# A change to a kernel

A Trainium2 kernel in Tile. Each change is traced through the code before it is run; then its result is given, and at the end why.

## The inputs

From the reference program:

~~~python
D_MODEL = 1024
BATCH = 1
SEQ = 1024
DEPTH = 2
GRID_W = 64
CTX_LEN = 256
A_WIDTH = D_MODEL // 4
A_GROUPS = 4
A_GDIM = A_WIDTH // A_GROUPS
CHUNK = 128
B_HEAD_DIM = 64
B_HEADS = (D_MODEL // 2) // B_HEAD_DIM
B_KV_HEADS = B_HEADS // 4
B_WIDTH = B_HEADS * B_HEAD_DIM
WINDOW = 128
BLOCK = 128
C_V_DIM = 64
C_QK_DIM = C_V_DIM // 2
C_HEADS = (D_MODEL // 4) // C_V_DIM
C_WIDTH = C_HEADS * C_V_DIM
Q_BLOCK = 128
MIX_WIDTH = A_WIDTH + B_WIDTH + C_WIDTH
PROJ_SIZES = (2 * A_WIDTH, B_WIDTH, B_KV_HEADS * B_HEAD_DIM, B_KV_HEADS * B_HEAD_DIM,
              C_HEADS * 2 * C_QK_DIM, C_HEADS * 2 * C_QK_DIM, C_WIDTH)
PROJ_WIDTH = sum(PROJ_SIZES)
D_FF = 256 * ((8 * D_MODEL // 3 + 255) // 256)
CONV_W = 3
ROPE_BASE = 10000.0
EPS = 1e-6
kernel_name = 'hybrid_parallel_heads_diffusion_trunk'
_drawn_inputs = setup_inputs
def setup_inputs(seed: int = 0) -> dict:
    key = jax.random.key(seed)
    ks = jax.random.split(key, 24)
    nrm = jax.random.normal
    f32 = jnp.float32
    L = DEPTH
    D = D_MODEL
    return {
        'x': nrm(ks[0], (BATCH, SEQ, D), f32),
        'c': nrm(ks[1], (BATCH, D), f32),
        'ctx': nrm(ks[2], (BATCH, CTX_LEN, D), f32),
        'c_ctx': nrm(ks[3], (D,), f32),
        'w_ada': nrm(ks[4], (L, D, 6 * D), f32) * (0.25 * D ** -0.5),
        'b_ada': nrm(ks[5], (L, 6 * D), f32) * 0.01,
        'norm1_g': 1.0 + 0.02 * nrm(ks[6], (L, D), f32),
        'norm2_g': 1.0 + 0.02 * nrm(ks[7], (L, D), f32),
        'w_in': nrm(ks[8], (L, D, PROJ_WIDTH), f32) * D ** -0.5,
        'a_ws': nrm(ks[9], (L, A_GROUPS, CHUNK, CHUNK), f32) * CHUNK ** -0.5,
        'a_bs': 1.0 + 0.02 * nrm(ks[10], (L, A_GROUPS, CHUNK), f32),
        'b_qnorm': 1.0 + 0.02 * nrm(ks[11], (L, B_HEAD_DIM), f32),
        'b_knorm': 1.0 + 0.02 * nrm(ks[12], (L, B_HEAD_DIM), f32),
        'b_sink': 0.5 * nrm(ks[13], (L, B_HEADS), f32),
        'c_qnorm': 1.0 + 0.02 * nrm(ks[14], (L, C_QK_DIM), f32),
        'c_knorm': 1.0 + 0.02 * nrm(ks[15], (L, C_QK_DIM), f32),
        'c_lam': 0.1 * nrm(ks[16], (L, 4, C_QK_DIM), f32),
        'c_subln': 1.0 + 0.02 * nrm(ks[17], (L, C_V_DIM), f32),
        'w_out': nrm(ks[18], (L, MIX_WIDTH, D), f32) * MIX_WIDTH ** -0.5,
        'w_up': nrm(ks[19], (L, D, 2 * D_FF), f32) * D ** -0.5,
        'conv_w': nrm(ks[20], (L, CONV_W, 1, 2 * D_FF), f32) * CONV_W ** -0.5,
        'conv_b': 0.01 * nrm(ks[21], (L, 2 * D_FF), f32),
        'w_down': nrm(ks[22], (L, D_FF, D), f32) * D_FF ** -0.5,
    }
def setup_inputs(seed=0):
    import zlib
    import numpy as np
    out = dict(_drawn_inputs(seed))
    spreads = {}
    factors = {'ctx': 3.442,
     'c_ctx': 2.785,
     'b_ada': 4.085,
     'norm1_g': 8.0,
     'norm2_g': 8.0,
     'a_bs': 8.0,
     'b_qnorm': 8.0,
     'b_knorm': 8.0,
     'b_sink': 8.0,
     'c_qnorm': 8.0,
     'c_knorm': 8.0,
     'c_lam': 8.0,
     'c_subln': 64.0,
     'conv_b': 8.0}
    for name, (base, spread) in spreads.items():
        noise = np.random.default_rng([zlib.crc32(name.encode()), seed]).standard_normal(out[name].shape)
        drawn = base * np.exp(spread * noise) if base else spread * noise
        out[name] = __import__('jax').numpy.asarray(drawn.astype(out[name].dtype))
    for name, factor in factors.items():
        out[name] = (out[name] * factor).astype(out[name].dtype)
    return out
~~~

## The kernel

This version passes the check below. Parts that the changes do not touch are left out, as marked.

~~~python
import math
from contextlib import ExitStack
import numpy as np
import concourse.bass as bass
import concourse.tile as tile
from concourse import mybir
from concourse._compat import with_exitstack
F32 = mybir.dt.float32
F32R = mybir.dt.float32r
BF16 = mybir.dt.bfloat16
AF = mybir.ActivationFunctionType
ALU = mybir.AluOpType
AX = mybir.AxisListType
PSUM = bass.MemoryType.PSUM
DRAM = bass.MemoryType.DRAM
HK = (16, 13, 20, 12)
WD = ("dppp", "pdpd", "dppp", "dddd")
NE = ("pd", "d", "pd", "pd", "p")
AD = "mmmmd"
AN = "am"
NF = (4, 4, 4, 4, 3, 3)
NH = (14, 20)
P = 128
D = 1024
KT = D // P
SEQ = 1024
LC = 256
NT = SEQ + LC
NLT = SEQ // P
DEPTH = 2
DFF = 2816
NFF = DFF // P
EPS = 1e-6
NEG = -1.0e30
CK, BK, CQ, BQ = 0, 256, 384, 640
NQK = 1152
KEYS = {"ck": (CK, 256, 32), "bk": (BK, 128, 64), "cq": (CQ, 256, 32), "bq": (BQ, 512, 64)}
TERMS = ((0, 0), (0, 1), (1, 0))
@with_exitstack
def trunk(ctx: ExitStack, tc: tile.TileContext, a: dict):
    nc = tc.nc
    act, dve, pool, pe, sp = nc.scalar, nc.vector, nc.gpsimd, nc.tensor, nc.sync
    def mkpool(name, bufs, side="left", space=None):
        kw = {"space": space} if space is not None else {}
        return tc.alloc_tile_pool(name=name, bufs=bufs, side=side, reuse_waits="tile", **kw)
    const = ctx.enter_context(tc.tile_pool(name="const", bufs=1))
    dram = ctx.enter_context(tc.tile_pool(name="dram", bufs=1, space=DRAM))
    wr = ctx.enter_context(tc.tile_pool(name="wr", bufs=3))
    ws = ctx.enter_context(tc.tile_pool(name="ws", bufs=3))
    sm = ctx.enter_context(tc.tile_pool(name="sm", bufs=4))
    cst = const.tile([P, 2 * P + 8], F32, name="cst")
    sp.dma_start(out=cst, in_=a["k_const"])
# ... lines 53 to 55 left out
    cbf = const.tile([P, 3 * P], BF16, name="cbf")
    ident_bf, mask_l, mask_u = cbf[:, 0:P], cbf[:, P:2 * P], cbf[:, 2 * P:3 * P]
    NR = 42
    cols = const.tile([P, NR], F32, name="cols")
    bcol = const.tile([P, DEPTH, 48], F32, name="bcol")
    mods = const.tile([P, DEPTH, 48, 2], F32, name="mods")
    amod = const.tile([P, DEPTH, 2, KT, 2], F32, name="amod")
    cw = const.tile([P, DEPTH, 4, 2 * NFF], F32, name="cw")
    bsh = const.tile([P, DEPTH, 4], F32, name="bsh")
    sg = const.tile([P, DEPTH], F32, name="sg")
    nsink = const.tile([P, DEPTH, 8], F32, name="nsink")
    nlam = const.tile([P, DEPTH], F32, name="nlam")
    cpad = const.tile([P, KT, 32], F32, name="cpad")
    four = const.tile([P, 32], F32, name="four")
    st = {"wd": 0}
    wb = {"zs": 4, "sq": 3, "kn": 3, "st": 2}
    xh = const.tile([P, KT], F32, name="xh")
    hal = const.tile([P, 2, KT, 2], F32R, name="hal")
    x_s = dram.tile([P, KT, NT], F32, name="x_s")
    qk_s = {(L, cb): dram.tile([2, n, NT], F32, name=f"qk_s{cb}{L}") for L in range(DEPTH)
            for cb, n in ((3, 256), (2, 384), (1, 512))}
    vb_s = [dram.tile([P, NT // P, P], F32, name=f"vb_s{L}") for L in range(DEPTH)]
    vc_s = [dram.tile([P, 4, NT // P, 64], F32, name=f"vc_s{L}") for L in range(DEPTH)]
    o_s = [dram.tile([2, D, NT], F32, name=f"o_s{L}") for L in range(DEPTH)]
    tab_s = {(L, k): dram.tile([NT, 2, KEYS[k][2]], F32, name=f"tab_{k}{L}") for L in range(DEPTH) for k in KEYS}
    E_ = {'p': pool, 'd': dve}
    def bcast_row(ap1, n):
        return ap1.rearrange("(o n) -> o n", o=1).to_broadcast([P, n])
    def sub(eng, lo, src, hi):
        eng.tensor_tensor(out=lo, in0=src, in1=hi.bitcast(F32), op=ALU.subtract)
    def wunit(src, nk, ncol, ws=ws, eng=pool):
        raw = wr.tile([P, nk, ncol], F32, tag="raw", name="raw")
        sp.dma_start(out=raw, in_=src.rearrange("(k p) c -> p k c", p=P))
        hl = ws.tile([P, 2, nk, ncol], F32R, tag="ws", name="wsp")
        act.activation(out=hl[:, 0], in_=raw, func=AF.Copy)
        if eng is pool and nk * ncol > 512:
            for k in range(nk):
                sub(eng, hl[:, 1, k], raw[:, k], hl[:, 0, k])
        else:
            sub(eng, hl[:, 1], raw, hl[:, 0])
        return hl
    def mm3(ps, w, h, nk, stat_w=True, first=True, last=True):
        for k in range(nk):
            for q, (i, j) in enumerate(TERMS):
                s = first and k == 0 and q == 0
                e = last and k == nk - 1 and q == 2
                if stat_w:
                    pe.matmul(ps, w(i, k), h(j, k), start=s, stop=e)
                else:
                    pe.matmul(ps, h(i, k), w(j, k), start=s, stop=e)
    def mod_chunk(L, ch, mkps, mkpt, ev, mkraw):
        ps = mkps()
        for c in range(2):
            for kth in range(2):
                raw = mkraw()
                c0 = ch * 512 + c * 256
                sp.dma_start(out=raw, in_=a["w_ada"][L, kth * 512:kth * 512 + 512, c0:c0 + 256]
                             .rearrange("(k p) c -> p k c", p=P))
                for j in range(4):
                    pe.matmul(ps[32 * j:32 * j + 32, c * 256:c * 256 + 256], cpad[:, 4 * kth + j, :], raw[:, j, :],
                              start=(kth == 0), stop=(kth == 1))
        dve.tensor_copy(ev, ps)
        pt = mkpt()
        for c in range(4):
            pe.transpose(pt[:, c * P:c * P + P], ev[:, c * P:c * P + P], ident)
        md = mods[:, L, ch * 4:ch * 4 + 4, :]
        dve.tensor_reduce(out=md, in_=pt.rearrange("p (c j s) -> p c s j", j=4, s=32)[:, :, 0:2, :], axis=AX.X,
                          op=ALU.add)
        dve.tensor_tensor(out=md, in0=md, in1=bcol[:, L, ch * 4:ch * 4 + 4].unsqueeze(2).to_broadcast([P, 4, 2]),
                          op=ALU.add)
    def mod_wide(L, ch, ns, mkraw, mkacc, mktr):
        acc = [mkacc() for _ in range(ns)]
        for j in range(4):
            raw = mkraw()
            sp.dma_start(out=raw, in_=a["w_ada"][L, j * 256:j * 256 + 256, ch * 512:ch * 512 + 512]
                         .rearrange("(k p) c -> p k c", p=P))
            for k in range(2):
# ... lines 133 to 139 left out
        for s in range(ns):
            tr = mktr()
            dve.transpose(tr, acc[s])
            dve.tensor_reduce(out=st["modr"][:, :, ch, :, s].rearrange("p b m -> p m b"),
                              in_=tr.rearrange("p (m b j) -> p m b j", b=4, j=32), axis=AX.X, op=ALU.add)
    def mod_sum(L, c0, c1, ns, mkps):
        ps = mkps()
        n = (c1 - c0) * 4 * ns
        for b in range(4):
            pe.matmul(ps[32 * b:32 * b + 32, 0:n], four, st["modr"][:, b, c0:c1, :, 0:ns].rearrange("p c m s -> p (c m) s"),
                      start=True, stop=True)
        dve.tensor_tensor(out=mods[:, L, 4 * c0:4 * c1, 0:ns], in0=ps[:, 0:n].rearrange("p (c s) -> p c s", s=ns),
                          in1=bcol[:, L, 4 * c0:4 * c1].unsqueeze(2).to_broadcast([P, 4 * (c1 - c0), ns]), op=ALU.add)
    def mod_scale(L, which):
        g = cols[:, 16 * L + 8 * which:16 * L + 8 * which + 8]
        c0 = 8 + 24 * which
        for s in range(2 - L * which):
            dve.scalar_tensor_tensor(out=amod[:, L, which, :, s], in0=mods[:, L, c0:c0 + 8, s], scalar=1.0,
                                     in1=g, op0=ALU.add, op1=ALU.mult)
    def norm_tile(L, which, src, s, hi, lo, mkps, mkbig, f=None, ss=None, eng=pool, add='a'):
        ms = sm.tile([P, 2], F32, tag="nms", name="nms")
        if ss is None:
            sq = mkbig()
            act.activation(out=sq, in_=src, func=AF.Square)
            red = sm.tile([P, P], F32, tag="red", name="red", bufs=1)
            dve.tensor_reduce(out=red, in_=sq.rearrange("p k t -> p t k"), axis=AX.X, op=ALU.add)
            ps = mkps()
            pe.transpose(ps[:, 0:P], red, ident)
            ss = ms[:, 0:1]
            dve.tensor_reduce(out=ss, in_=ps[:, 0:P], axis=AX.X, op=ALU.add)
        dve.tensor_scalar(out=ms[:, 1:2], in0=ss, scalar1=1.0 / D, scalar2=EPS, op0=ALU.mult, op1=ALU.add)
        rs = sm.tile([P, 1], F32, tag="nrs", name="nrs")
        pool.tensor_tensor(out=rs, in0=ms[:, 1:2], in1=mhalf[:, 0:1], op=ALU.pow)
        dg = sm.tile([P, P], F32, tag="dg", name="dg", bufs=2)
        dve.tensor_scalar(out=dg, in0=ident, scalar1=rs, scalar2=None, op0=ALU.mult)
        bc = mkps()
        pe.matmul(bc[:, 0:P], ones, dg, start=True, stop=True)
        f = mkbig() if f is None else f
        dve.tensor_tensor(out=f, in0=src, in1=bc[:, 0:P].unsqueeze(1).to_broadcast([P, KT, P]), op=ALU.mult)
        for k in range(KT):
            sc, sh = amod[:, L, which, k, s:s + 1], mods[:, L, 24 * which + k, s:s + 1]
            if add == 'd' or (add == 'm' and k % 2):
                dve.tensor_scalar(out=f[:, k], in0=f[:, k], scalar1=sc, scalar2=sh, op0=ALU.mult, op1=ALU.add)
            else:
                act.activation(out=f[:, k], in_=f[:, k], func=AF.Identity, scale=sc, bias=sh)
        act.activation(out=hi, in_=f, func=AF.Copy)
        sub(eng, lo, f, hi)
    def setup_c(ini, ips):
        cc = ini.tile([16, P], F32, name="cc")
        sp.dma_start(out=cc[0:8], in_=a["c"][0].rearrange("(k p) -> k p", p=P))
        sp.dma_start(out=cc[8:16], in_=a["c_ctx"].rearrange("(k p) -> k p", p=P))
        pr = ips()
        pe.transpose(pr[:, :16], cc, ident[:16, :16])
        th = ini.tile([P, 2, 16], F32, name="th")
        dve.tensor_copy(th[:, 0], pr[:, :16])
        act.activation(out=th[:, 1], in_=th[:, 0], func=AF.Tanh, scale=0.5)
        dve.scalar_tensor_tensor(out=th[:, 1], in0=th[:, 1], scalar=1.0, in1=th[:, 0], op0=ALU.add, op1=ALU.mult)
        dve.memset(cpad, 0.0)
        dve.tensor_reduce(out=four, in_=ident.rearrange("p (a i) -> p i a", i=32), axis=AX.X, op=ALU.add)
        for s in range(2):
            dve.tensor_scalar(out=cpad[:, :, s], in0=th[:, 1, 8 * s:8 * s + 8], scalar1=0.5, scalar2=None,
                              op0=ALU.mult)
        brow = ini.tile([96, P], F32, name="brow")
        sp.dma_start(out=brow, in_=a["b_ada"].rearrange("l (m p) -> (l m) p", p=P))
        pb = ips()
        pe.transpose(pb[:, :96], brow, ident[:96, :96])
        dve.tensor_copy(bcol, pb[:, :96].rearrange("p (l m) -> p l m", l=2))
    def setup(ini, ips):
        rows = ini.tile([NR, P], F32, name="rows")
        for L in range(DEPTH):
            sp.dma_start(out=rows[16 * L:16 * L + 8], in_=a["norm1_g"][L].rearrange("(k p) -> k p", p=P))
            sp.dma_start(out=rows[16 * L + 8:16 * L + 16], in_=a["norm2_g"][L].rearrange("(k p) -> k p", p=P))
            sp.dma_start(out=rows[32 + 4 * L:36 + 4 * L], in_=a["a_bs"][L])
            for h in range(2):
                sp.dma_start(out=rows[40 + L:41 + L, 64 * h:64 * h + 64], in_=a["c_subln"][L:L + 1, :])
        pr = ips()
        pe.transpose(pr[:, :NR], rows, ident[:NR, :NR])
        dve.tensor_copy(cols, pr[:, :NR])
    def load_wst(L, p, tag, mkp):
        wsr = p.tile([P, 512], F32, tag=tag, name="wsr", bufs=wb["zs"])
        sp.dma_start(out=wsr.rearrange("p (g q) -> p g q", g=4), in_=a["a_ws"][L].rearrange("g p q -> p g q"))
        pw = mkp()
        for g in range(4):
            pe.transpose(pw[:, g * P:g * P + P], wsr[:, g * P:g * P + P], ident)
        wst = st["wst"] = p.tile([P, 4, P], F32, tag="wst", name="wst", bufs=1)
        dve.tensor_copy(wst, pw.rearrange("p (g q) -> p g q", g=4))
    def setup2(ini, L, mkp):
        if L == 0:
            mk = ini.tile([P, 3 * P], F32, name="mk")
            sp.dma_start(out=mk, in_=a["k_mask"])
            dve.tensor_copy(cbf, mk)
            dve.tensor_scalar(out=bsh, in0=cols[:, 32:40].rearrange("p (l g) -> p l g", l=2), scalar1=0.5,
                              scalar2=None, op0=ALU.mult)
        for nm, d in (("c", 32), ("b", 64)):
            base = ini.tile([P, 2, NT // P, d], F32, tag=f"base{nm}", name="tbase")
            sp.dma_start(out=base, in_=a[f"k_rope_{nm}"].rearrange("(i p) c d -> p c i d", p=P))
            for w in "kq":
                gt = ini.tile([P, 2, d], F32, tag="gt", name="gt", bufs=2)
                sp.dma_start(out=gt[:, 0], in_=bcast_row(a[f"{nm}_{w}norm"][L], d))
                if w == "q":
                    dve.tensor_scalar(out=gt[:, 0], in0=gt[:, 0], scalar1=float(d) ** -0.5, scalar2=None,
                                      op0=ALU.mult)
                gg = gt.rearrange("p c (a b f) -> p c a b f", a=2, b=2)
                for b in range(2):
                    dve.tensor_copy(gg[:, 1, :, b, :], gg[:, 0, :, 1 - b, :])
                tb = ini.tile([P, 2, NT // P, d], F32, tag="tb", name="tb")
                for c in range(2):
                    E_["dp"[L]].tensor_tensor(out=tb[:, c], in0=base[:, c],
                                       in1=gt[:, c].unsqueeze(1).to_broadcast([P, NT // P, d]), op=ALU.mult)
                for c in range(2):
                    sp.dma_start(out=tab_s[L, nm + w][:, c].rearrange("(i p) d -> p i d", p=P), in_=tb[:, c])
        li = 0.8 - 0.6 * math.exp(-0.3 * L)
        dve.tensor_scalar(out=sg[:, L:L + 1], in0=cols[:, 40 + L:41 + L], scalar1=1.0 - li, scalar2=None,
                          op0=ALU.mult)
        snk = ini.tile([P, 8], F32, tag="snk", name="snk")
        sp.dma_start(out=snk, in_=bcast_row(a["b_sink"][L], 8))
        dve.tensor_scalar(out=nsink[:, L, :], in0=snk, scalar1=-1.0, scalar2=None, op0=ALU.mult)
        lp = ini.tile([P, 4, 32], F32, tag="lp", name="lp")
        sp.dma_start(out=lp, in_=bcast_row(a["c_lam"][L].rearrange("m d -> (m d)"), 128)
                     .rearrange("p (m d) -> p m d", m=4))
        pd = ini.tile([P, 2, 32], F32, tag="pd", name="pd")
        dve.tensor_tensor(out=pd, in0=lp[:, 0:4:2, :], in1=lp[:, 1:4:2, :], op=ALU.mult)
        sd = ini.tile([P, 2], F32, tag="sd", name="sd")
        dve.tensor_reduce(out=sd, in_=pd, axis=AX.X, op=ALU.add)
        act.activation(out=sd, in_=sd, func=AF.Exp)
        dve.scalar_tensor_tensor(out=nlam[:, L:L + 1], in0=sd[:, 1:2], scalar=-li, in1=sd[:, 0:1],
                                 op0=ALU.add, op1=ALU.subtract)
        cr = ini.tile([2 * NFF, 4, P], F32, tag="cr", name="cr")
        for j in range(3):
            sp.dma_start(out=cr[:, j, :], in_=a["conv_w"][L, j, 0].rearrange("(f p) -> f p", p=P))
        sp.dma_start(out=cr[:, 3, :], in_=a["conv_b"][L].rearrange("(f p) -> f p", p=P))
        pc = mkp()
        for j in range(4):
            pe.transpose(pc[:, j * 44:j * 44 + 44], cr[:, j, :], ident[:44, :44])
        dve.tensor_copy(cw[:, L], pc[:, :176].rearrange("p (j f) -> p j f", j=4))
        dve.tensor_scalar(out=cw[:, L, :, NFF:], in0=cw[:, L, :, NFF:], scalar1=0.5, scalar2=None, op0=ALU.mult)
    def load_x(i, wk, mkps):
        src = a["x"][0, i * P:i * P + P, :] if i < NLT else a["ctx"][0, (i - NLT) * P:(i - NLT) * P + P, :]
        xin = wk.tile([P, D], F32, tag="xin", name="xin")
        sp.dma_start(out=xin, in_=src)
        xc = wk.tile([P, KT, P], F32, tag="xc", name="xc", bufs=3)
        sq = wk.tile([P, D], F32, tag="nb", name="nb")
        ss = sm.tile([P, 1], F32, tag="xss", name="xss")
        act.activation(out=sq, in_=xin, func=AF.Square, accum_out=ss)
        for g in range(2):
            px = mkps()
            for k in range(4):
                kk = 4 * g + k
                pe.transpose(px[:, k * P:k * P + P], xin[:, kk * P:kk * P + P], ident)
            if g:
                dve.tensor_copy(xc[:, 4:8], px.rearrange("p (k t) -> p k t", k=4))
            else:
                act.activation(out=xc[:, 0:4], in_=px.rearrange("p (k t) -> p k t", k=4), func=AF.Copy)
        sp.dma_start(out=x_s[:, :, i * P:i * P + P], in_=xc)
        return xc, ss
    def reload_x(i, wk):
        xc = wk.tile([P, KT, P], F32, tag="xc", name="xc", bufs=1)
        sp.dma_start(out=xc, in_=x_s[:, :, i * P:i * P + P])
        return xc
    def rms_rope(L, zap, key, ti, wk, kn):
        _, n, d = KEYS[key]
        ns = n // d
        tb = wk.tile([P, 2, 64], F32, tag="tab", name="tab", bufs=2)
        sp.dma_start(out=tb[:, :, :d], in_=tab_s[L, key][ti * P:ti * P + P])
        sq = wk.tile([P, 512], F32, tag="sq", name="sq", bufs=wb["sq"])
        act.activation(out=sq[:, :n], in_=zap, func=AF.Square)
        ss = sm.tile([P, 2, 8], F32, tag="ss", name="ss")
# ... lines 307 to 309 left out
        rs = sm.tile([P, 8], F32, tag="rs", name="rs")
# ... lines 311 to 313 left out
        r2 = wk.tile([P, 512], F32, tag="sq", name="r2", bufs=wb["sq"])
# ... lines 315 to 324 left out
    def to_scratch(src, nct, wk, mkps, store):
        tp = mkps()
        for c in range(nct):
            pe.transpose(tp[:, c * P:c * P + P], src[:, c * P:c * P + P], ident)
        st = wk.tile([P, 2 * 512], F32R, tag="st", name="st", bufs=wb["st"])
        n = nct * P
        act.activation(out=st[:, 0:n], in_=tp[:, :n], func=AF.Copy)
        sub(dve, st[:, n:2 * n], tp[:, :n], st[:, 0:n])
        store(st[:, 0:2 * n].bitcast(F32).rearrange("p (h c t) -> p h c t", h=2, t=P))
    def to_qk(src, nct, L, cb, ti, wk, mkps):
        dst = qk_s[L, cb][:, 0:nct * P, ti * P:ti * P + P]
        def store(st):
            if nct * P == qk_s[L, cb].shape[1]:
                sp.dma_start(out=dst.rearrange("h (c p) t -> p (h c) t", p=P), in_=st.rearrange("p h c t -> p (h c) t"))
            else:
                sp.dma_start(out=dst.rearrange("h p t -> p h t"), in_=st[:, :, 0])
        to_scratch(src, nct, wk, mkps, store)
    def inproj_w(L, cb, wx):
        return [wunit(a["w_in"][L, u * 256:u * 256 + 256, cb * 512:cb * 512 + 512], 2, 512, wx if u == 3 else ws,
                      eng=E_[WD[st["wd"]][u]]) for u in range(4)]
    def inproj(L, cb, tiles, hts, wk, wx, mkz, mkps, ws_=None):
        last = L == DEPTH - 1
        ws_ = ws_ or inproj_w(L, cb, wx)
        for i in tiles:
# ... lines 349 to 352 left out
            zs = wk.tile([P, 512], F32, tag="zs", name="zs", bufs=wb["zs"])
# ... lines 354 to 357 left out
            if cb == 3:
                sp.dma_start(out=vc_s[L][:, :, i, :], in_=z[:, 256:512].rearrange("p (n d) -> p n d", d=64))
                ko = wk.tile([P, 512], F32, tag="kn", name="ko", bufs=wb["kn"])
                rms_rope(L, z[:, 0:256], "ck", i, wk, ko[:, 0:256])
                to_qk(ko, 2, L, 3, i, wk, mkps)
            elif cb == 2:
                sp.dma_start(out=vb_s[L][:, i, :], in_=z[:, 128:256])
                ko = wk.tile([P, 512], F32, tag="kn", name="ko", bufs=wb["kn"])
# ... lines 366 to 371 left out
            elif cb == 1:
                ko = wk.tile([P, 512], F32, tag="kn", name="kn", bufs=wb["kn"])
                rms_rope(L, z, "bq", i, wk, ko)
                to_qk(ko, 4, L, 1, i, wk, mkps)
            else:
                x2 = wk.tile([P, 512], F32, tag="sq", name="x2", bufs=wb["sq"])
# ... lines 378 to 383 left out
                sv_ = wk.tile([P, 512], F32, tag="kn", name="sv_", bufs=wb["kn"])
                act.activation(out=sv_[:, :256], in_=g[:, 256:512], func=AF.Square)
                ss = sm.tile([P, 2, 8], F32, tag="ss", name="ss")
# ... lines 387 to 390 left out
                rs = sm.tile([P, 8], F32, tag="rs", name="rs")
# ... lines 392 to 404 left out
                def store(st):
                    for h in range(2):
                        sp.dma_start(out=o_s[L][h, 0:256, i * P:i * P + P].rearrange("(c p) t -> p c t", p=P),
                                     in_=st[:, h])
                to_scratch(g, 2, wk, mkps, store)
        return ws_
    EW, KB = 642, 3
    def negmax(neg, s_ap, init, acc):
        dve.tensor_scalar(out=neg, in0=s_ap, scalar1=-1.0, scalar2=init, op0=ALU.mult, op1=ALU.min, accum_out=acc)
    def attend(units):
        units[0][0]()
        for i, (_, scores) in enumerate(units):
            if i + 1 < len(units):
                units[i + 1][0]()
            scores()
    def units_b(L, tiles, at, mkS, mkT, mkO):
# ... lines 421 to 430 left out
        def unit(g):
            u = {}
            def load():
                if g == 0:
                    V = both["V"] = at.tile([P, 6, P], F32, tag="V", name="Vb", bufs=1)
                    if nwt:
                        sp.dma_start(out=V[:, 0:nwt], in_=vb_s[L][:, w0:w1])
                    sp.dma_start(out=V[:, nwt:nwt + 2], in_=vb_s[L][:, NLT:NLT + 2])
                K = u["K"] = [at.tile([P, NT], F32R, tag="K", name="Kb", bufs=KB) for _ in range(2)]
                twice = lambda ap: ap.unsqueeze(1).to_broadcast([64, 2, ap.shape[-1]])
                for h in range(2):
                    src = qk_s[L, 2][h, 64 * g:64 * g + 64]
                    if nwt:
                        sp.dma_start(out=K[h][:, 0:cc].bitcast(F32), in_=twice(src[:, w0 * P:w1 * P]))
                    sp.dma_start(out=K[h][:, cc:cc + LC].bitcast(F32), in_=twice(src[:, SEQ:NT]))
                qp = at.tile([P, 4, 2 * P], F32R, tag="q", name="qb", bufs=1)
                t0 = tiles[0] * P
                for gg in range(4):
                    r0 = 256 * g + 64 * gg
                    sp.dma_start(out=qp[:, gg, 0:nq * P].bitcast(F32),
                                 in_=qk_s[L, 1][:, r0:r0 + 64, t0:t0 + nq * P].rearrange("h d t -> d h t"))
                u["q"] = [qp[:, :, ti * P:ti * P + P] for ti in range(nq)]
            def scores():
                K, q = u["K"], u["q"]
                u["dg"] = dgs = [at.tile([P, 4, P], F32, tag="dgb", name="dgb", bufs=2) for _ in tiles]
                lss = [sm.tile([P, 4], F32, tag="ls", name="ls") for _ in tiles]
                for hp in range(2):
                    pp = []
                    for ti, n in enumerate(tiles):
# ... lines 460 to 463 left out
                        pb = at.tile([P, 2, EW], F32, tag="e", name="pb", bufs=4)
# ... lines 465 to 467 left out
                        for j in range(2):
                            hd = 4 * g + 2 * hp + j
                            dve.tensor_copy(pb[:, j, nk:nk + 1], nsink[:, L, hd:hd + 1])
                            nms.append(sm.tile([P, 2], F32, tag="nm", name="nm"))
                        for j in range(2 if nw else 0):
                            hd = 4 * g + 2 * hp + j
                            lhs = q[ti][:, 2 * hp + j, :]
                            S = mkS()
# ... lines 476 to 483 left out
                        S = mkS()
# ... lines 485 to 503 left out
            def outputs(hp, pp):
                V = both["V"]
# ... lines 506 to 509 left out
                for kk in range(max(len(x_[1]) for x_ in info) + 1):
                    tis = [ti for ti in range(nq) if kk < len(info[ti][1])]
                    new = None
                    if tis:
# ... lines 514 to 518 left out
                        PT = at.tile([P, 512], F32, tag="PT", name="PT", bufs=3)
# ... lines 520 to 538 left out
                ob = at.tile([P, 512], F32, tag="PT", name="ob", bufs=3)
                act.activation(out=ob[:np_], in_=po[:np_], func=AF.Copy)
                dve.tensor_tensor(out=ob[:np_], in0=bc[:np_], in1=ob[:np_], op=ALU.mult)
                st = [at.tile([P, 512], F32R, tag="PT", name="stb", bufs=3) for _ in range(2)]
# ... lines 543 to 551 left out
    def units_c(L, hd, groups, at, mkS, mkT, mkO):
# ... lines 553 to 557 left out
        def unit(gi, tiles):
            nq = len(tiles)
            u = {}
            def load():
                if gi == 0:
                    K = head["K"] = [at.tile([P, NT], F32R, tag="K", name="Kc", bufs=KB) for _ in range(2)]
                    for m in range(2):
                        r0 = hd * 64 + 32 * m
                        for r in range(2):
                            sp.dma_start(out=K[m][64 * r:64 * r + 64, :nk].bitcast(F32),
                                         in_=qk_s[L, 3][:, r0:r0 + 32, k0:NT].rearrange("h d t -> d h t"))
                    V = head["V"] = at.tile([P, NT // P, 64], F32, tag="V", name="Vc", bufs=1)
                    sp.dma_start(out=V[:, :nkt], in_=vc_s[L][:, hd, k0 // P:])
                q = u["q"] = at.tile([P, 2, 2 * P], F32R, tag="qc", name="qc", bufs=2)
                t0 = tiles[0] * P
                for m in range(2):
                    r0 = 128 + hd * 64 + 32 * m
                    for r in range(2):
                        src = qk_s[L, 2][r, r0:r0 + 32, t0:t0 + nq * P]
                        sp.dma_start(out=q[64 * r:64 * r + 64, m, :nq * P].bitcast(F32),
                                     in_=src.unsqueeze(1).to_broadcast([32, 2, nq * P]))
            def scores():
                K, q = head["K"], u["q"]
                l1 = u["l1"] = sm.tile([P, 2, 2], F32, tag="l1", name="l1")
                Ps = []
                for ti in range(nq):
                    es = []
                    for m in range(2):
                        nm = sm.tile([P, 3], F32, tag="nmc", name="nmc")
                        e = at.tile([P, 2 * EW], F32, tag="e", name="ec", bufs=4)
                        acc = 3.0e38
                        for c, o in enumerate(range(0, nk, 512)):
                            w_ = min(512, nk - o)
                            S = mkS()
# ... lines 592 to 597 left out
                    rho = sm.tile([P, 2], F32, tag="rho", name="rho")
# ... lines 599 to 605 left out
            def outputs(Ps):
                V = head["V"]
# ... lines 608 to 610 left out
                def pv():
                    q0 = ready.pop(0)
                    nb = min(4, nkt - q0)
                    for b in range(nb):
                        for ti in range(nq):
                            pe.matmul(po[64 * ti:64 * ti + 64, 0:P], V[:, q0 + b, :],
                                      PTs[q0, ti][:, b * P:b * P + P],
                                      start=(q0 + b == 0), stop=(q0 + b == nkt - 1))
                    return nb * 233.0
                for q0, ti in todo:
# ... lines 621 to 624 left out
                    PT = PTs[q0, ti] = at.tile([P, 512], F32, tag="PT", name="PT", bufs=3)
# ... lines 626 to 633 left out
                on = at.tile([P, P], F32, tag="on", name="on")
                act.activation(out=on[:nr], in_=po[:nr, 0:P], func=AF.Copy)
                tail(on)
            def tail(on):
# ... lines 638 to 641 left out
                oq = at.tile([P, P], F32, tag="on", name="oq")
                act.activation(out=oq[:, :nr], in_=tq[:, :nr], func=AF.Copy)
                tq = oq
                o2 = at.tile([P, P], F32, tag="on", name="o2")
                act.activation(out=o2[:, :nr], in_=tq[:, :nr], func=AF.Square)
                ss = sm.tile([P, 2], F32, tag="css", name="css")
                dve.tensor_reduce(out=ss[:, :nq], in_=o2[:, :nr].rearrange("p (s d) -> p s d", d=64), axis=AX.X,
                                  op=ALU.add)
                rl = sm.tile([P, 2], F32, tag="rl", name="rl")
# ... lines 651 to 655 left out
                rs = sm.tile([P, 2], F32, tag="crs", name="crs")
                pool.tensor_tensor(out=rs[:, :nq], in0=ss[:, :nq], in1=mhalf[:, :nq], op=ALU.pow)
                dve.tensor_tensor(out=rs[:, :nq], in0=rs[:, :nq], in1=rl[:, :nq], op=ALU.mult)
                o3 = at.tile([P, P], F32, tag="on", name="o3")
# ... lines 660 to 664 left out
                st = at.tile([P, 2, P], F32R, tag="stc", name="stc", bufs=1)
# ... lines 666 to 673 left out
        return [unit(gi, t) for gi, t in enumerate(groups)]
    def attn_b(L, tiles, at, mkS, mkT, mkO):
        attend(units_b(L, tiles, at, mkS, mkT, mkO))
    def attn_c(L, hd, groups, at, mkS, mkT, mkO):
        attend(units_c(L, hd, groups, at, mkS, mkT, mkO))
    def prep_loads(L, G, p):
        wd = G["W"]
        xg = p.tile([P, KT, wd], F32, tag="xg", name="xg", bufs=1)
        oT = p.tile([P, 2, KT, wd], F32R, tag="h", name="oT", bufs=1)
        def load(k):
            for (xc, n, pieces) in G["op"]:
                for (tok, o, m, s) in pieces:
                    for h in range(2):
                        sp.dma_start(out=oT[:, h, k:k + 2, xc + o:xc + o + m].bitcast(F32),
                                     in_=o_s[L][h, k * P:k * P + 2 * P, tok:tok + m].rearrange("(c p) t -> p c t", p=P))
        return xg, oT, [lambda k=k: load(k) for k in range(0, KT, 2)]
    def prep(L, G, p, mp, pl=None):
# ... lines 691 to 696 left out
        for (xc, n, pieces) in G["op"]:
# ... lines 698 to 706 left out
        hT = p.tile([P, 2, KT, wd], F32R, tag="h", name="h2", bufs=1)
        if G["xh"]:
            dve.tensor_copy(hT[:, :, :, 0:2], hal.bitcast(F32))
        big = lambda: mp.tile([P, KT, P], F32, name="nb", tag="nb", bufs=2)
        for i, (xc, hc, s) in enumerate(G["norm"]):
            norm_tile(L, 1, xg[:, :, xc:xc + P], s, hT[:, 0, :, hc:hc + P], hT[:, 1, :, hc:hc + P], mkU, big,
                      add=AN[L])
        def halo():
            if G["halo"] is not None:
                hc, xc = G["halo"]
                dve.tensor_copy(hal, hT[:, :, :, hc:hc + 2].bitcast(F32))
                dve.tensor_copy(xh, xg[:, :, xc])
        return xg, hT, halo
    GB = 5
    def mlp(L, G, xg, hT, halo, mp, hook=lambda f: None):
# ... lines 722 to 727 left out
        WM = N + (N & 1)
        def up(f):
            t2 = []
            for half in range(2):
# ... lines 732 to 735 left out
                t = mp.tile([P, N + (N & 1)], F32, tag=f"t{half}", name="t")
# ... lines 737 to 751 left out
            th = mp.tile([P, N + (N & 1)], F32, tag="th", name="th", bufs=1)
# ... lines 753 to 755 left out
            g = mp.tile([P, 2, WM], F32R, tag="g", name="g", bufs=GB)
# ... lines 757 to 784 left out
    def finish(L, G, xg, mp):
# ... lines 786 to 790 left out
        for (tok, xc, n) in G["out"]:
            for o in range(0, n, P):
                m = min(P, n - o)
                ot = mp.tile([P, KT, P], F32, name="ot", tag="nb", bufs=2)
# ... lines 795 to 823 left out
    A1 = [[(2, 3), (4, 5)], [(6, 7)]]
    psA = mkpool("psA", 1, "right", PSUM)
    psS = mkpool("psS", 3, "right", PSUM)
    psT = mkpool("psT", 1, "right", PSUM)
    psD = mkpool("psD", 2, "left", PSUM)
    mkS = lambda: psS.tile([P, 512], F32, tag="S", name="S")
    mkT = lambda: psT.tile([P, 512], F32, tag="T", name="T", bufs=2)
    mkU = lambda: psT.tile([P, 512], F32, tag="T", name="U", bufs=2)
    mkO = lambda: psA.tile([P, 512], F32, tag="O", name="O")
    zc = [0, False]
    def mkz():
        zc[0] += 1
        if zc[1] and zc[0] % 2:
            return psS.tile([P, 512], F32, tag="S", name="zS")
        return psD.tile([P, 512], F32, tag="z", name="z")
    def wide(on):
        zc[1] = on
    def norms(L, tiles, hts, hp, nwk, mk, at=None, pre=None, eng='p', add='a'):
        if at is not None:
            big = lambda: at.tile([P, 2 * EW], F32, tag="e", name="nb", bufs=4)[:, :D].rearrange(
                "p (k t) -> p k t", t=P)
        else:
            big = lambda: nwk.tile([P, KT, P], F32, tag="nb", name="nb", bufs=2 - L)
        def load(i):
            if L == 0:
                return load_x(i, nwk, mk)
            if at is None:
                return reload_x(i, nwk), None
            xc = big()
            sp.dma_start(out=xc, in_=x_s[:, :, i * P:i * P + P])
            return xc, None
        ahead = 1 - L
        q = pre or [load(i) for i in tiles[:ahead]]
        ahead = max(ahead, len(q))
        for n, i in enumerate(tiles):
            q += [load(j) for j in tiles[n + ahead:n + ahead + 1]]
            xc, ss = q[n]
            h = hp.tile([P, 2, KT, P], F32R, tag="h", name="h")
            norm_tile(L, 0, xc, int(i >= NLT), h[:, 0], h[:, 1], mk, big, xc, ss, E_[eng[n % len(eng)]], add[n % len(add)])
            hts[i] = h
    nwk = mkpool("nwk0", 2, "left")
    ini2 = mkpool("ini2", 1, "left")
    ini = mkpool("ini", 1, "right")
    setup_c(ini, mkU)
    def modwide(L, ch, ns, p):
        mod_wide(L, ch, ns, lambda: p.tile([P, 2, 512], F32, tag="mraw", name="mraw", bufs=3),
                 lambda: p.tile([P, 512], F32, tag="mev", name="mev", bufs=2),
                 lambda: p.tile([P, 512], F32, tag="mtr", name="mtr"))
    def modset(L, chs, evp, evt, rawp, rawt, rawb, mkps, mkpt):
        for ch in chs:
            mod_chunk(L, ch, mkps, mkpt, evp.tile([P, 512], F32, tag=evt, name="mev", bufs=wb.get(evt, 1)),
                      lambda: rawp.tile([P, 4, 256], F32, tag=rawt, name="mraw", bufs=rawb))
    modset(0, (2,), ini, "mev", ini, "mraw", 16, mkz, mkU)
    pre = [load_x(i, nwk, mkT) for i in (8, 9)]
    modset(0, (3, 0, 1), ini, "mev", ini, "mraw", 16, mkz, mkU)
    setup(ini, mkU)
    mod_scale(0, 0)
    ini.release()
    hp = mkpool("h0", 8, "right")
    wk = mkpool("wk0", 2, "right")
    wx = mkpool("wx0", 1, "right")
    hts = {}
    def ipset(L, tiles, cbs, wk_=None, wx_=None, w=None):
        for cb in cbs:
            wl = inproj(L, cb, tiles, hts, wk_ or wk, wx_ or wx, mkz, mkU, w)
            w = None
        return wl
    al, be = (8, 9, 0, 1, 2), (3, 4, 5, 6, 7)
    norms(0, al, hts, hp, nwk, mkT, pre=pre, eng=NE[0], add=AD[0])
    setup2(ini2, 0, mkU)
    ipset(0, al, (3, 2))
    norms(0, be, hts, hp, nwk, mkT, eng=NE[1], add=AD[1])
    ini2.release()
    nwk.release()
    load_wst(0, wk, "zs", mkU)
    at = mkpool("at0", 2, "left")
    ipset(0, al, (1,))
    for hd in range(4):
        attn_c(0, hd, [(8, 9)], at, mkS, mkT, mkO)
    for t in ((8, 9), (0, 1)):
        attn_b(0, t, at, mkS, mkT, mkO)
    ipset(0, al, (0,))
    st["wd"] = 1
    ipset(0, be, (3, 2))
    for hd in range(4):
        attn_c(0, hd, [(0, 1)], at, mkS, mkT, mkO)
    ipset(0, be, (1,))
    modset(0, range(4, 8), wk, "kn", wr, "raw", 3, mkz, mkU)
    ipset(0, be, (0,))
    modset(0, range(8, 12), wk, "kn", wr, "raw", 3, mkz, mkU)
    mod_scale(0, 1)
    wx.release()
    wk.release()
    hp.release()
    def attn(L, tiles):
        for t in tiles:
            attn_b(L, t, at, mkS, mkT, mkO)
        for hd in range(4):
            attn_c(L, hd, tiles, at, mkS, mkT, mkO)
    def ahead(L, G, p, f, at_f, key):
        if f == at_f - 4:
            st["pl"] = prep_loads(L, G, p)
        if at_f - 4 <= f < at_f:
            st["pl"][2].pop(0)()
        if f == at_f:
            st[key] = prep(L, G, p, M, st["pl"])
    M = mkpool("M0", 2, "right")
    X2 = mkpool("X2", 1, "right")
    X1 = mkpool("X1", 1, "right")
    attn(0, [(2, 3)])
    x1 = prep(0, G0[0], X1, M)
    attn(0, [(4, 5), (6, 7)])
    def hook(f):
        ahead(0, G0[1], X2, f, HK[0], "x2")
# ... lines 938 to 942 left out
    ini = mkpool("mo0", 1, "right")
    modr = lambda: st.update(modr=ini.tile([P, 4, 12, 4, 2], F32, name="modr"))
    modr()
    def hook(f):
        ahead(0, G0[2], X3, f, HK[1], "x3")
        if f in (0, 3, 6, 9):
            modwide(1, f // 3, 2, ini)
    wide(True)
    mlp(0, G0[1], *st["x2"], M, hook)
    finish(0, G0[1], st["x2"][0], M)
    mod_sum(1, 0, 4, 2, mkU)
    ini.release()
    X2.release()
    M.release()
    M = mkpool("M1", 2, "left")
    hp = mkpool("h1", 4, "right")
    nwk = mkpool("nwk1", 2, "right")
    ini = mkpool("mo1", 1, "right")
    modr()
    hts = {}
    al, be = (8, 9, 0, 1), (2, 3, 4, 5, 6, 7)
    def hook(f):
        if f < 8:
            modwide(1, 4 + f, 1, ini)
        if f == 3:
            setup2(ini, 1, mkT)
        if f == NH[0]:
            mod_sum(1, 4, 12, 1, mkU)
            mod_scale(1, 0)
            mod_scale(1, 1)
            ini.release()
            st["wd"] = 2
            wb.update({k: 2 for k in wb})
            st["wk"] = mkpool("wk1", 2, "right")
            st["wx"] = mkpool("wx1", 1, "right")
            norms(1, al, hts, hp, nwk, mkT, eng=NE[2], add=AD[2])
        if f == NH[1]:
            ipset(1, al, (2,), st["wk"], st["wx"])
    mlp(0, G0[2], *st["x3"], M, hook)
    finish(0, G0[2], st["x3"][0], M)
    M.release()
    X3.release()
    wk, wx = st["wk"], st["wx"]
    st["wd"] = 3
    at = mkpool("at1", 2, "left")
# ... lines 988 to 992 left out
    ipset(1, be, (3, 2), w=w)
# ... lines 994 to 1004 left out
    M = mkpool("M2", 2, "right")
# ... lines 1006 to 1016 left out
    def hook(f):
        ahead(1, G1[1], X2, f, HK[2], "x2")
# ... lines 1019 to 1023 left out
    def hook(f):
        ahead(1, G1[2], X3, f, HK[3], "x3")
# ... lines 1026 to 1037 left out
_INS = ['x', 'c', 'ctx', 'c_ctx', 'w_ada', 'b_ada', 'norm1_g', 'norm2_g', 'w_in', 'a_ws', 'a_bs', 'b_qnorm',
        'b_knorm', 'b_sink', 'c_qnorm', 'c_knorm', 'c_lam', 'c_subln', 'w_out', 'w_up', 'conv_w', 'conv_b', 'w_down']
def _rope_table(d):
    rows = SEQ // 64
    row = np.repeat(np.arange(rows, dtype=np.float32), 64)
    col = np.tile(np.arange(64, dtype=np.float32), rows)
    nf = d // 4
    inv = np.float32(10000.0) ** (-np.arange(nf, dtype=np.float32) / np.float32(nf))
    ang = np.stack([row[:, None] * inv, col[:, None] * inv], axis=1).astype(np.float32)
    cos, sin = np.cos(ang), np.sin(ang)
    c = np.concatenate([np.stack([cos, cos], axis=2).reshape(SEQ, d), np.ones((LC, d))])
    s = np.concatenate([np.stack([-sin, sin], axis=2).reshape(SEQ, d), np.zeros((LC, d))])
    return np.ascontiguousarray(np.stack([c, s], axis=1).astype(np.float32))
def _constants():
    k = np.ones((P, 2 * P + 8), np.float32)
    i = np.arange(P)
    k[:, 0:P] = np.eye(P)
    k[:, 2 * P:] = -0.5
    m = np.zeros((P, 3 * P), np.float32)
    m[:, 0:P] = np.eye(P)
    m[:, P:2 * P] = np.where(i[None, :] >= i[:, None], 0.0, NEG)
    m[:, 2 * P:3 * P] = np.where(i[None, :] <= i[:, None], 0.0, NEG)
    return {"k_const": k, "k_mask": m, "k_rope_b": _rope_table(64), "k_rope_c": _rope_table(32)}
def kernel(**inputs):
# ... lines 1062 to 1065 left out
    src = {n: np.ascontiguousarray(inputs[n]) for n in _INS}
    src.update(_constants())
    for n, v in src.items():
        arrays[f"in_{n}_dram"] = v
        aps[n] = nc.dram_tensor(f"in_{n}_dram", v.shape, mybir.dt.from_np(v.dtype), kind="ExternalInput").ap()
    aps["out"] = nc.dram_tensor("out_0_dram", (1, SEQ, D), F32, kind="ExternalOutput").ap()
# ... lines 1072 to 1076 left out
~~~

## The check

Each version is built for the chip and then run in the instruction-level simulator with its race detector on. The run must end, and the outputs must be finite and agree with the reference within bounds. A version can fail by a data race, a semaphore race, a deadlock, NaN or inf, wrong values, a read of memory that it has not written, or a refusal by the build. The simulator fills memory that was never written with NaN and refuses most reads of bytes that still belong to an earlier tile. Tile gives a tile its slot at its first write; tiles of one tag take their slots in the order in which the code first writes them, while other ready work may be reordered; a deadlock over slots is found when the kernel is built.

## Change 1, to the kernel above

~~~diff
--- before.py
+++ after.py
@@ -15,7 +15,7 @@
 DRAM = bass.MemoryType.DRAM
 HK = (16, 13, 20, 12)
 WD = ("dppp", "pdpd", "dppp", "dddd")
-NE = ("pd", "d", "pd", "pd", "p")
+NE = ("dd", "d", "pd", "pd", "p")
 AD = "mmmmd"
 AN = "am"
 NF = (4, 4, 4, 4, 3, 3)
@@ -105,15 +105,15 @@
                     pe.matmul(ps, h(i, k), w(j, k), start=s, stop=e)
     def mod_chunk(L, ch, mkps, mkpt, ev, mkraw):
         ps = mkps()
-        for c in range(2):
-            for kth in range(2):
-                raw = mkraw()
-                c0 = ch * 512 + c * 256
-                sp.dma_start(out=raw, in_=a["w_ada"][L, kth * 512:kth * 512 + 512, c0:c0 + 256]
-                             .rearrange("(k p) c -> p k c", p=P))
-                for j in range(4):
-                    pe.matmul(ps[32 * j:32 * j + 32, c * 256:c * 256 + 256], cpad[:, 4 * kth + j, :], raw[:, j, :],
-                              start=(kth == 0), stop=(kth == 1))
+        for q in range(4):
+            raw = mkraw()
+            sp.dma_start(out=raw, in_=a["w_ada"][L, q * 256:q * 256 + 256, ch * 512:ch * 512 + 512]
+                         .rearrange("(k p) c -> p k c", p=P))
+            for c in range(2):
+                for i in range(2):
+                    j = 2 * (q % 2) + i
+                    pe.matmul(ps[32 * j:32 * j + 32, c * 256:c * 256 + 256], cpad[:, 2 * q + i, :],
+                              raw[:, i, c * 256:c * 256 + 256], start=(q < 2), stop=(q >= 2))
         dve.tensor_copy(ev, ps)
         pt = mkpt()
         for c in range(4):
@@ -264,6 +264,7 @@
         act.activation(out=sd, in_=sd, func=AF.Exp)
         dve.scalar_tensor_tensor(out=nlam[:, L:L + 1], in0=sd[:, 1:2], scalar=-li, in1=sd[:, 0:1],
                                  op0=ALU.add, op1=ALU.subtract)
+    def setup3(ini, L, mkp):
         cr = ini.tile([2 * NFF, 4, P], F32, tag="cr", name="cr")
         for j in range(3):
             sp.dma_start(out=cr[:, j, :], in_=a["conv_w"][L, j, 0].rearrange("(f p) -> f p", p=P))
@@ -823,12 +824,12 @@
                segs=[(0, 386, [(0, 386, 1, 386, 0, 0)])], out=[(639, 0, 385)])]
     A1 = [[(2, 3), (4, 5)], [(6, 7)]]
     psA = mkpool("psA", 1, "right", PSUM)
-    psS = mkpool("psS", 3, "right", PSUM)
+    psS = mkpool("psS", 2, "right", PSUM)
     psT = mkpool("psT", 1, "right", PSUM)
     psD = mkpool("psD", 2, "left", PSUM)
     mkS = lambda: psS.tile([P, 512], F32, tag="S", name="S")
     mkT = lambda: psT.tile([P, 512], F32, tag="T", name="T", bufs=2)
-    mkU = lambda: psT.tile([P, 512], F32, tag="T", name="U", bufs=2)
+    mkU = lambda: psT.tile([P, 512], F32, tag="U", name="U")
     mkO = lambda: psA.tile([P, 512], F32, tag="O", name="O")
     zc = [0, False]
     def mkz():
@@ -863,6 +864,7 @@
             hts[i] = h
     nwk = mkpool("nwk0", 2, "left")
     ini2 = mkpool("ini2", 1, "left")
+    wx = mkpool("wx0", 1, "right")
     ini = mkpool("ini", 1, "right")
     setup_c(ini, mkU)
     def modwide(L, ch, ns, p):
@@ -872,16 +874,17 @@
     def modset(L, chs, evp, evt, rawp, rawt, rawb, mkps, mkpt):
         for ch in chs:
             mod_chunk(L, ch, mkps, mkpt, evp.tile([P, 512], F32, tag=evt, name="mev", bufs=wb.get(evt, 1)),
-                      lambda: rawp.tile([P, 4, 256], F32, tag=rawt, name="mraw", bufs=rawb))
+                      lambda: rawp.tile([P, 2, 512], F32, tag=rawt, name="mraw", bufs=rawb))
     modset(0, (2,), ini, "mev", ini, "mraw", 16, mkz, mkU)
+    setup(ini, mkU)
     pre = [load_x(i, nwk, mkT) for i in (8, 9)]
     modset(0, (3, 0, 1), ini, "mev", ini, "mraw", 16, mkz, mkU)
-    setup(ini, mkU)
     mod_scale(0, 0)
+    w3 = inproj_w(0, 3, wx)
+    pre.append(load_x(0, nwk, mkT))
     ini.release()
     hp = mkpool("h0", 8, "right")
     wk = mkpool("wk0", 2, "right")
-    wx = mkpool("wx0", 1, "right")
     hts = {}
     def ipset(L, tiles, cbs, wk_=None, wx_=None, w=None):
         for cb in cbs:
@@ -891,7 +894,8 @@
     al, be = (8, 9, 0, 1, 2), (3, 4, 5, 6, 7)
     norms(0, al, hts, hp, nwk, mkT, pre=pre, eng=NE[0], add=AD[0])
     setup2(ini2, 0, mkU)
-    ipset(0, al, (3, 2))
+    ipset(0, al, (3, 2), w=w3)
+    setup3(ini2, 0, mkU)
     norms(0, be, hts, hp, nwk, mkT, eng=NE[1], add=AD[1])
     ini2.release()
     nwk.release()
@@ -912,9 +916,9 @@
     ipset(0, be, (0,))
     modset(0, range(8, 12), wk, "kn", wr, "raw", 3, mkz, mkU)
     mod_scale(0, 1)
-    wx.release()
     wk.release()
     hp.release()
+    wx.release()
     def attn(L, tiles):
         for t in tiles:
             attn_b(L, t, at, mkS, mkT, mkO)
@@ -966,6 +970,7 @@
             modwide(1, 4 + f, 1, ini)
         if f == 3:
             setup2(ini, 1, mkT)
+            setup3(ini, 1, mkT)
         if f == NH[0]:
             mod_sum(1, 4, 12, 1, mkU)
             mod_scale(1, 0)
~~~

### Trace

1. Hunks in order.
- `NE[0]` "pd" to "dd": the `sub` engine in `norm_tile` for tiles `al` becomes dve throughout.
- `mod_chunk`: loop becomes q (4 loads of 256 rows × 512 columns), c, i; `start=(q < 2)`, `stop=(q >= 2)`; touches `ps` (one bank from `mkz`), `cpad`, `raw`.
- `setup3` splits the conv-weight part off `setup2`: `cr`, `pc`, `cw`.
- `psS` bufs 3 to 2; `mkU` gets its own tag "U" in `psT`.
- `wx` pool is opened before `ini`.
- `modset` raw shape [P,4,256] to [P,2,512].
- `setup` moves earlier; `w3 = inproj_w(0, 3, wx)` and a third `load_x` are issued before `ini.release()`.
- `ipset(0, al, (3, 2), w=w3)`, then `setup3(ini2, 0, mkU)`.
- `wx.release()` moves after `hp.release()`.
- `setup3(ini, 1, mkT)` is added at f == 3.

2. PSUM banks. Before: psA 1, psS 3, psT "T" 2, psD 2 = 8. After: psA 1, psS 2, "T" 2, "U" 1 (pool bufs 1), psD 2 = 8. Each tile is [P,512] fp32, one 2 KiB bank. The total fits exactly.

3. Index mapping in `mod_chunk`. Load q holds rows q·256 + k·128 + p, so `raw[:, i]` is global K-tile 2q+i, paired with `cpad[:, 2 * q + i, :]`. Correct pairing. j = 2(q%2)+i: q=0 gives j 0,1 (K-tiles 0,1); q=1 gives j 2,3 (K-tiles 2,3); q=2 gives j 0,1 (K-tiles 4,5); q=3 gives j 2,3 (K-tiles 6,7). Quadrant j should hold K-tile j plus K-tile j+4, as before, and the later `tensor_reduce` over j sums all four. Shapes: lhsT [128,32], rhs [128,256], output 32 partitions × 256 columns starting at 32j. Legal. `raw` is 2×512×4 = 4 KiB per partition, the same as 4×256×4.

4. Do the start flags survive the new order? `ps` is one bank: columns 0:256 (c=0) and 256:512 (c=1) share it. The Trainium skill, "PSUM — Partial Sum Buffer", states that a matmul with the first flag clears the written-bits of the whole 2 KiB bank on the quadrants it writes, and that a matmul without it overwrites where the bit is clear. The Trainium skill, "TensorE: Matmul & The Clock Gate", states that matmuls start and end in program order.
The passing order for quadrant 0: (c0,kth0,start), (c0,kth1,add), (c1,kth0,start), (c1,kth1,add). The c0 group is complete before the c1 start clears the bits; data stays.
The new order for quadrant 0 (i=0):
- q=0, c=0, start: clear bank × quadrant 0; write A0 into columns 0:256; bits set on 0:256.
- q=0, c=1, start: clear bank × quadrant 0 again; write B0 into 256:512; bits set on 256:512 only. Bits on 0:256 are now clear.
- q=1 writes quadrants 2 and 3 and leaves quadrant 0 alone.
- q=2, c=0, `start=False`: bits on 0:256 clear, so A4 overwrites A0.
- q=2, c=1, `start=False`: bits set, result B0 + B4.
Quadrant 1 runs identically in q=0 and q=2; quadrants 2 and 3 in q=1 and q=3. In every quadrant columns 0:256 end with only K-tile j+4. The contribution of contraction rows 0 to 511 is lost for the first half of each 512-column chunk.

5. Could Tile reorder so that the c0 group closes first? All sixteen matmuls write the tile `ps`, and q=2 also needs a later DMA. Two groups open in one bank × quadrant, both with start, yield a loss under any order except the closed-group one; the written order is interleaved, and no line forces the other. The chip follows the bits. There every element of `ps` is written, so `dve.tensor_copy(ev, ps)` reads finite data and no unwritten bytes.

6. Size of the error. `modset` covers all 12 chunks of layer 0: (2), (3,0,1), 4–7, 8–11. Half of every shift, scale and gate column for layer 0 misses half of its dot product. For the latent stream each half has magnitude about 0.25·rms(silu(c))/√2, roughly 0.1; for the context stream, with `c_ctx` scaled by 2.785, larger. `amod` multiplies (1 + scale) by gains near 8, so normalised activations are off by about ten percent on half the features. That is finite and far outside the precision a kernel with split hi/lo matmuls is held to. Layer 1 uses `mod_wide` and is unaffected directly.

7. Does a single "U" slot deadlock? Visible users: `setup_c` writes `pr`, copies it out, then writes `pb`. `mod_chunk` takes one such tile, `pt`, after `ps`, which is tag "z", is copied out. `setup`, `load_wst`, `setup3`, `mod_sum`, `to_scratch` each take one tile and read it out directly. `norm_tile` from `prep` takes `ps`, finishes it with `dve.tensor_reduce(out=ss, in_=ps[:, 0:P], ...)`, then writes `bc`, which depends on that reduce anyway. None holds two at once. Parts of inproj, prep, mlp and finish, where other uses of `mkU` might stand, are left out.

8. `psS` at 2 slots. `mkS` tiles in scores and `mkz` under `wide(True)` rotate through two banks; the lines that read and release S are left out, so the visible code shows no cycle and none can be confirmed.

9. Third preloaded x. `xc` has `bufs=3`; `pre` holds tiles 8, 9, 0, so `ahead` = 3. At n=0 `load(1)` needs a fourth `xc` slot, freed when `norm_tile` of tile 8 finishes with `sub(eng, lo, f, hi)`. That norm needs `mods`, `amod`, "T" slots and an `h` slot. Tile 1's transposes take both "T" slots (`px`) in code order before tile 8's `bc`, and their copies wait on the fourth `xc`. In the passing code, `ahead` = 2 made that load the third `xc`, so it had a slot. Now: `px` (g=0, g=1) are written, hold both "T" slots until copied into `xc`; `xc` waits for tile 8's release; tile 8's release needs `bc = mkps()`, tag "T", written after both `px` in code order, with `mk` = `mkT` and bufs 2. `bc` needs a "T" slot freed by a copy into the fourth `xc`.

10. Test of step 9 for an exit. With L=0 `ss` is given, so tile 8 needs only `bc` from "T". `norms(0, al, hts, hp, nwk, mkT, pre=pre, ...)` passes `mkT`. The line `q += [load(j) for j in tiles[n + ahead:n + ahead + 1]]` precedes `norm_tile`; tiles[3] = 1. `xc` tiles 8, 9, 0 are all still to be read by their norms, which use `xc` in place as `f`. "T" order: px(1,g0), px(1,g1), bc(8). Both `px` are released only by copies into xc(1). xc(1) waits on xc(8); xc(8) waits on bc(8); bc(8) waits on px(1,g0). The cycle closes with no outside line to break it. `xss` (4 slots) and `xin` (2) add no exit.

11. Remaining hunks. `cols` is written by `setup` before `mod_scale` and `setup2`. `cw[:, L]` is written by `setup3` before `ini2.release()` for layer 0 and at f == 3 for layer 1, before `ini.release()` at f == 14. `w3` takes three "ws" slots plus `wx`, read by cb=3, after which `w = None`. Right-side releases run wk, hp, wx, the reverse of opening. `sub` on dve has SBUF operands from partition 0.

12. Weighing. Two faults follow from printed lines. The lost accumulation in `mod_chunk` would give wrong finite values on a chip. The slot cycle xc(1), xc(8), bc(8), px(1) holds on every schedule and is found when the kernel is built, ahead of any run. The forecast is a deadlock.

Verdict before the run: it deadlocks (chance of passing: 2 in 100).

### Result

The version deadlocked.

~~~text
DeadlockException: Deadlock detected!
Tile xc_389 (needed by I-398, InstActivation from kernel.py::293) is waiting for a slot of tag 'xc' (without tag= or offset=, a tile's tag is its name) of pool 'nwk0' (bufs=3); all of that tag's slots are held by xc_198, xc_217, xc_363.
Tile T_413 (needed by I-414, InstMatmult from kernel.py::176) is waiting for a slot of tag 'T' (without tag= or offset=, a tile's tag is its name) of pool 'psT' (bufs=2); all of that tag's slots are held by T_393, T_399.
Tile dg_470 (needed by I-471, InstTensorScalarPtr from kernel.py::174) is waiting for a slot of tag 'dg' (without tag= or offset=, a tile's tag is its name) of pool 'sm' (bufs=2); all of that tag's slots are held by dg_411, dg_450.
Tile xin_1227 (needed by I-1228, InstDMACopy from kernel.py::280) is waiting for a slot of tag 'xin' (without tag= or offset=, a tile's tag is its name) of pool 'nwk0' (bufs=2); all of that tag's slots are held by xin_1208, xin_426.
Tile wsp_840 (needed by I-841, InstActivation from kernel.py::90) is waiting for a slot of tag 'ws' of pool 'ws' (bufs=3); all of that tag's slots are held by wsp_340, wsp_345, wsp_351.
Tile raw_855 (needed by I-856, InstDMACopy from kernel.py::88) is waiting for a slot of tag 'raw' (without tag= or offset=, a tile's tag is its name) of pool 'wr' (bufs=3); all of that tag's slots are held by raw_838, raw_843, raw_849.
Tile tab_714 (needed by I-715, InstDMACopy from kernel.py::304) is waiting for a slot of tag 'tab' (without tag= or offset=, a tile's tag is its name) of pool 'wk0' (bufs=2); all of that tag's slots are held by tab_612, tab_663.
If the tiles on a line above must be live at the same time, raise bufs= for their tag or give some of them another tag.
  line 1077, in kernel: with tile.TileContext(nc, schedule_with_timeline_sim=True) as tc:
~~~

## Trying a fix

Steps 9 and 10: `xc_389` is the fourth `xc`, `T_413` is `bc`, and `T_393`, `T_399` are `px`. Repair the lookahead in `norms`, keeping three `xc`; a fourth costs 4 KiB. Step 4's lost sums need one 512-column group per quadrant.

~~~diff
--- before.py
+++ after.py
@@ -110,9 +110,8 @@
             sp.dma_start(out=raw, in_=a["w_ada"][L, q * 256:q * 256 + 256, ch * 512:ch * 512 + 512]
                          .rearrange("(k p) c -> p k c", p=P))
-            for c in range(2):
-                for i in range(2):
-                    j = 2 * (q % 2) + i
-                    pe.matmul(ps[32 * j:32 * j + 32, c * 256:c * 256 + 256], cpad[:, 2 * q + i, :],
-                              raw[:, i, c * 256:c * 256 + 256], start=(q < 2), stop=(q >= 2))
+            for i in range(2):
+                j = 2 * (q % 2) + i
+                pe.matmul(ps[32 * j:32 * j + 32, :], cpad[:, 2 * q + i, :], raw[:, i, :],
+                          start=(q < 2), stop=(q >= 2))
         dve.tensor_copy(ev, ps)
         pt = mkpt()
@@ -856,7 +855,7 @@
         ahead = 1 - L
         q = pre or [load(i) for i in tiles[:ahead]]
-        ahead = max(ahead, len(q))
+        ahead = max(ahead, len(q) - 1)
         for n, i in enumerate(tiles):
-            q += [load(j) for j in tiles[n + ahead:n + ahead + 1]]
+            q += [load(j) for j in tiles[len(q):n + ahead + 1]]
             xc, ss = q[n]
             h = hp.tile([P, 2, KT, P], F32R, tag="h", name="h")
~~~

With three preloads, `ahead` is 2 and n=0 loads nothing; tile 1 is loaded at n=1, after the code of tile 8's norm, so `bc` precedes its `px`. Calls without `pre` load as before. Each quadrant now has one start and one accumulating matmul over 512 columns, exactly one bank. No space is added. The remaining risk is the left-out users of `psS`, now 2 slots, and of the single "U" slot, which the first deadlock may have hidden. Chance of passing: 77 in 100.

The patched version passed the check.

The pass confirms that the patched version builds and computes within bounds, and it did not run on a chip. It does not prove the two hunks apart: neither was run alone. The patch cures the slot cycle and gives each quadrant a single group. It keeps the third preload but gives up the third tile of lookahead in `norms`, so tile 1 is loaded after tile 8's norm in code order. Step 4's sums did not strictly need one 512-column group: by the written-bits alone, a start on only the first matmul issued in each quadrant would also keep them, since the later group uses other columns and finds its bits clear.

## Why change 1 failed

The rule comes from the check: a tile gets its slot at its first write, and tiles of one tag are first written in code order. In the passing kernel `pre` held two tiles and `ahead` was 2, so at n=0 a third `xc` slot was free, and the fourth `xc` came after tile 8's `bc`.

The second fault has its own rule, from the Trainium skill, "PSUM — Partial Sum Buffer": a start clears the written-bits of the whole bank on its quadrants. The passing kernel finished columns 0:256 before it started 256:512.

On a chip. The build stops while the instructions are being ordered, so no program exists and nothing reaches a chip.

The trace in hindsight. No forecast was overturned: steps 9 and 10 decided the case, and the build stopped on their cycle. Steps 7 and 8 rested partly on left-out lines; the patched version keeps the single "U" slot and `psS` at 2, so those doubts are settled for the build and the simulator. The lost accumulation of steps 4 to 6 was never run, since the build stopped first and the patched version no longer has it. Step 6 guessed at the bounds of the check, which are not printed.

To carry over. When a preload is deepened, count the live tiles of that tag against `bufs` at the next load. If all slots are full, check whether the instruction that frees one needs a slot of another tag that the waiting load has already taken in code order.
